# A change to a kernel

A Trainium2 kernel in raw Bass. Each change is traced through the code before it is run; then its result is given, and at the end why.

## The inputs

From the reference program:

~~~python
D_MODEL = 1024
BATCH = 1
SEQ = 512
DEPTH = 2
CHUNK = 64
QBLOCK = 128
EPS = 1e-6
ADA_STD = 0.2
D_FF = 4 * D_MODEL
MIX_A = D_MODEL // 2
POOL_WINDOWS = (2, 4, 8, 16)
POOL_GROUPS = len(POOL_WINDOWS)
POOL_CH = MIX_A // POOL_GROUPS
MIX_B = D_MODEL - MIX_A
SSM_GROUP = 16
SSM_GROUPS = MIX_B // SSM_GROUP
SSM_STATE = 64
DT_MIN = 1e-3
DT_MAX = 1e-1
HEAD_DIM = 64
C_HEADS = (D_MODEL // 2) // HEAD_DIM
D_HEADS = (D_MODEL // 2) // HEAD_DIM
C_W = C_HEADS * HEAD_DIM
D_W = D_HEADS * HEAD_DIM
IDX_HEADS = 8
IDX_DIM = 64
IDX_SCALE = (IDX_HEADS ** -0.5) * (IDX_DIM ** -0.5)
TOPK_MAX = 256
IN_CD_WIDTHS = (C_W, C_W, C_W, IDX_HEADS * IDX_DIM, IDX_DIM, IDX_HEADS, D_W, D_W, D_W)
IN_CD = sum(IN_CD_WIDTHS)
N_EVEN = (DEPTH + 1) // 2
N_ODD = DEPTH // 2
kernel_name = "hybrid_pool_s5_dsa_stickbreak_trunk"
_drawn_inputs = setup_inputs
def setup_inputs(seed: int = 0) -> dict:
    key = jax.random.key(seed)
    ks = jax.random.split(key, 26)
    f32 = jnp.float32
    nrm = lambda k, shape, s: jax.random.normal(k, shape, f32) * s
    D = D_MODEL
    G, P, C = SSM_GROUPS, SSM_STATE, SSM_GROUP
    return {
        "x": nrm(ks[0], (BATCH, SEQ, D), 1.0),
        "c": nrm(ks[1], (BATCH, D), 1.0),
        "norm_g": 1.0 + nrm(ks[2], (DEPTH, 2, D), 0.1),
        "ada_w": nrm(ks[3], (DEPTH, 2, D, 3 * D), ADA_STD * D ** -0.5),
        "ada_b": nrm(ks[4], (DEPTH, 2, 3 * D), 0.01),
        "mlp_w1": nrm(ks[5], (DEPTH, D, D_FF), D ** -0.5),
        "mlp_w2": nrm(ks[6], (DEPTH, D_FF, D), D_FF ** -0.5),
        "ab_w_in": nrm(ks[7], (N_EVEN, D, MIX_A + MIX_B), D ** -0.5),
        "ab_w_out": nrm(ks[8], (N_EVEN, MIX_A + MIX_B, D), (MIX_A + MIX_B) ** -0.5),
        "pool_w": nrm(ks[9], (N_EVEN, POOL_GROUPS, POOL_CH, POOL_CH), POOL_CH ** -0.5),
        "pool_scale": 1.0 + nrm(ks[10], (N_EVEN, MIX_A), 0.1),
        "ssm_lam_re": -0.5 + nrm(ks[11], (N_EVEN, G, P), 0.01),
        "ssm_lam_im": jnp.pi * jnp.arange(P, dtype=f32) + nrm(ks[12], (N_EVEN, G, P), 0.01),
        "ssm_log_dt": jax.random.uniform(ks[13], (N_EVEN, G), f32, math.log(DT_MIN), math.log(DT_MAX)),
        "ssm_b_re": nrm(ks[14], (N_EVEN, G, P, C), (2 * C) ** -0.5),
        "ssm_b_im": nrm(ks[15], (N_EVEN, G, P, C), (2 * C) ** -0.5),
        "ssm_c_re": nrm(ks[16], (N_EVEN, G, C, P), (2 * P) ** -0.5),
        "ssm_c_im": nrm(ks[17], (N_EVEN, G, C, P), (2 * P) ** -0.5),
        "ssm_d": nrm(ks[18], (N_EVEN, MIX_B), 1.0),
        "glu_w": nrm(ks[19], (N_EVEN, MIX_B, MIX_B), MIX_B ** -0.5),
        "glu_b": nrm(ks[20], (N_EVEN, MIX_B), 0.01),
        "cd_w_in": nrm(ks[21], (N_ODD, D, IN_CD), D ** -0.5),
        "cd_w_out": nrm(ks[22], (N_ODD, C_W + D_W, D), (C_W + D_W) ** -0.5),
        "final_g": 1.0 + nrm(ks[23], (D,), 0.1),
    }
def setup_inputs(seed=0):
    import zlib
    import numpy as np
    out = dict(_drawn_inputs(seed))
    spreads = {}
    factors = {'ssm_lam_re': 64.0,
     'ssm_b_re': 3.076,
     'ssm_b_im': 3.373,
     'ssm_c_re': 3.248,
     'ssm_c_im': 3.056,
     'glu_b': 25.979}
    for name, (base, spread) in spreads.items():
        noise = np.random.default_rng([zlib.crc32(name.encode()), seed]).standard_normal(out[name].shape)
        drawn = base * np.exp(spread * noise) if base else spread * noise
        out[name] = __import__('jax').numpy.asarray(drawn.astype(out[name].dtype))
    for name, factor in factors.items():
        out[name] = (out[name] * factor).astype(out[name].dtype)
    return out
~~~

## The kernel

This version passes the check below. Parts that the changes do not touch are left out, as marked.

~~~python
import math
import concourse.bass as bass
from concourse import mybir
ALU = mybir.AluOpType
ACT = mybir.ActivationFunctionType
F32 = mybir.dt.float32
F32R = mybir.dt.float32r
I32 = mybir.dt.int32
AX_X = mybir.AxisListType.X
P = 128
D = 1024
L = 512
KC = D // P
NB = L // P
FF = 4 * D
SQ = KC - 1
SLOT = 256
QUARTERS = 4
QT = FF // QUARTERS // P
EPS = 1e-6
CHUNK = 64
HALF = D // 2
G, S, C = 32, 64, 16
RUN = P // C
NRUN = L // RUN
GT = G // 2
WINDOWS = (2, 4, 8, 16)
PAD = 16
H, HD = 8, 64
TOPK = 128
IDX_SCALE = (8 ** -0.5) * (64 ** -0.5)
SLOPES = [2.0 ** (-8.0 * (h + 1) / H) for h in range(H)]
UNSEEN = -1.0e30
TAKEN = -3.0e38
FAR = 1.0e30
ADA_Q = 3 * D // 4
ADA_RING = 3
ADA_FIRST = 10
def trunk(nc, x, c, norm_g, ada_w, ada_b, mlp_w1, mlp_w2, ab_w_in, ab_w_out, pool_w, pool_scale,
          ssm_lam_re, ssm_lam_im, ssm_log_dt, ssm_b_re, ssm_b_im, ssm_c_re, ssm_c_im, ssm_d,
          glu_w, glu_b, cd_w_in, cd_w_out, final_g, out):
    cursor = [(nc.sbuf_base + 63) // 64 * 64]
    def place(name, shape, dt=F32, offset=None):
        size = 4 * math.prod(shape[1:])
        if offset is None:
            offset = cursor[0]
            cursor[0] += (size + 31) // 32 * 32
        return nc.alloc_sbuf_tensor_at(name, shape, dt, offset=offset)
    xT = place("xT", [P, KC, L])
    h_at = cursor[0]
# ... lines 51 to 77 left out
    def lay(at, name, shape, dt=F32):
        t = place(name, shape, dt, offset=at[0])
        at[0] += (4 * math.prod(shape[1:]) + 31) // 32 * 32
        return t
    ada_first = place("ada_first", [P, ADA_FIRST, ADA_Q], F32, offset=w_at)
    at = [h_at]
# ... lines 84 to 92 left out
    at = [arena]
    f_at = arena
# ... lines 95 to 97 left out
    g_re = lay(at, "g_re", [P, GT, RUN + 1, C])
    g_ni = lay(at, "g_ni", [P, GT, RUN + 1, C])
    toep = lay(at, "toep", [P, G, P])
    e_at = at[0]
    e_re = lay(at, "e_re", [P, GT, P])
    e_im = lay(at, "e_im", [P, GT, P])
    u_at = at[0]
    u_run = lay(at, "u_run", [P, G, NRUN])
    rot_c = lay(at, "rot_c", [P, GT, NRUN])
    rot_s = lay(at, "rot_s", [P, GT, NRUN])
    assert at[0] <= nc.sbuf_usable_end, (at[0], nc.sbuf_usable_end)
    at = [f_at]
    ub = lay(at, "ub", [P, 4, RUN, NRUN])
    kr = place("kr", [2 * C, GT, P], F32, offset=at[0])
    ua = lay(at, "ua", [P, 4, L + PAD])
    at = [f_at]
    b_re = lay(at, "b_re", [P, GT, 2, NRUN])
    b_im = place("b_im", [P, GT, 2, NRUN], F32, offset=h_at + 4 * KC * L + 2 * KC * L)
    y_act = place("y_act", [P, 4, L], F32, offset=f_at)
    at = [e_at]
    s_re = lay(at, "s_re", [P, GT, NRUN])
    s_im = lay(at, "s_im", [P, GT, NRUN])
    s_t1 = lay(at, "s_t1", [P, GT, NRUN])
    s_t2 = lay(at, "s_t2", [P, GT, NRUN])
    sq_x = place("sq_x", [P, 4, L], F32, offset=e_at + 8192)
    f_tmp = place("f_tmp", [P, GT, RUN, C], F32, offset=e_at)
    y_run = place("y_run", [P, G, NRUN], F32, offset=e_at)
    at = [e_at]
    yg_hi = lay(at, "yg_hi", [P, 4, L], F32R)
    yg_lo = lay(at, "yg_lo", [P, 4, L], F32R)
    y_t = place("y_t", [P, 4, L], F32, offset=u_at)
    gate_t = place("gate_t", [P, 4, L], F32, offset=u_at)
    cat_f = place("cat_f", [P, 4, L], F32, offset=u_at + 8192)
    at = [u_at]
    pw_re = lay(at, "pw_re", [P, GT, RUN + 1])
    pw_im = lay(at, "pw_im", [P, GT, RUN + 1])
    pw_ni = lay(at, "pw_ni", [P, GT, RUN + 1])
    cb = [lay(at, f"cb{i}", [P, GT, C]) for i in range(2)]
    bb = [lay(at, f"bb{i}", [P, GT, C]) for i in range(2)]
    assert at[0] <= u_at + 8192
    at = [u_at + 8192]
# ... lines 139 to 144 left out
    at = [arena]
# ... lines 146 to 149 left out
    at = [arena]
# ... lines 151 to 162 left out
    at = [idx_at]
# ... lines 164 to 172 left out
    def probs(step, i):
        if step % 2:
            return probs_b[:, p_at[i]:p_at[i] + (i + 1) * P]
        return work[i][:, 0:(i + 1) * P]
    y_out = place("y_out", [P, NB, D], F32, offset=arena)
    psum = nc.alloc_psum_tensor("psum", [P, 8 * L], F32)
    bank = [psum[:, i * L:(i + 1) * L] for i in range(8)]
    u_dram = nc.dram_tensor("u_scratch", (HALF, L), F32, kind="Internal").ap()
    y_dram = nc.dram_tensor("y_scratch", (HALF, L), F32, kind="Internal").ap()
    def sem(name):
        return nc.alloc_semaphore(name)
    def cols(w, c0, n=SLOT):
        return w.rearrange("(k p) n -> p k n", p=P)[:, :, c0:c0 + n]
    slots = []
    AB_IN = len(slots)
    slots += [cols(ab_w_in[0], c0) for c0 in (HALF, HALF + SLOT, 0, SLOT)]
    GLU = len(slots)
    slots += [glu_w[0].rearrange("(k p) n -> p k n", p=P)]
    AB_OUT = len(slots)
    slots += [cols(ab_w_out[0], c0) for c0 in range(0, D, SLOT)]
    MLP = [len(slots)]
    slots += [None] * (8 * QUARTERS)
    CD_IN = len(slots)
    CD = dict(qc=0, kc=512, vc=1024, qi=1536, ki=2048, wi=2112, qd=2120, kd=2632, vd=3144)
# ... lines 197 to 199 left out
        for half in range(1 if name == "ki" else 2):
            cd_slots.append((name, half))
            slots.append(None if name == "ki" else cols(cd_w_in[0], CD[name] + half * SLOT))
    KI = CD_IN + cd_slots.index(("ki", 0))
    CD_OUT = len(slots)
# ... lines 205 to 207 left out
    NSLOT = len(slots)
    INDEX = [(i, h) for i in range(1, NB) for h in range(8)]
    INDEX_GROUP = 4
    index_first = CD_IN + cd_slots.index(("qd", 0))
    def index_group(n, r):
        at_ = 2 * (n - index_first) + r
        if at_ < 0:
            return range(0)
        return range(min(at_ * INDEX_GROUP, len(INDEX)), min((at_ + 1) * INDEX_GROUP, len(INDEX)))
# ... lines 217 to 226 left out
    first_tile, drains = [], []
# ... lines 228 to 238 left out
    tile_done = sem("tile_done")
# ... lines 240 to 287 left out
    u_out = sem("u_out")
# ... lines 289 to 292 left out
    x_squared = sem("x_squared")
    sq_ready = sem("sq_ready")
    u_in = sem("u_in")
    ua_pad = sem("ua_pad")
    pooled = sem("pooled")
    pool_ps = sem("pool_ps")
    inj_ps = sem("inj_ps")
    inj_read = sem("inj_read")
    states = sem("states")
    y_ps = sem("y_ps")
    y_copied = sem("y_copied")
    y_out_s = [sem(f"y_out{i}") for i in range(2)]
    y_in = [sem(f"y_in{i}") for i in range(2)]
    gelu_hi = sem("gelu_hi")
    gelu_lo = sem("gelu_lo")
    cat_mid = sem("cat_mid")
    cat_hi = sem("cat_hi")
    cat_ready = sem("cat_ready")
    l1_consts = sem("l1_consts")
    wi_ps = sem("wi_ps")
    wi_ready = sem("wi_ready")
    idx_ps = sem("idx_ps")
    idx_rel = sem("idx_rel")
    idx_acc = sem("idx_acc")
    dsel_ready = sem("dsel_ready")
# ... lines 318 to 339 left out
    out_done = sem("out_done")
    def w1_src(layer, q, i):
        return mlp_w1[layer].rearrange("(k p) n -> p k n", p=P)[
            :, :, bass.ds(q * (FF // QUARTERS) + i * SLOT, SLOT)]
    def w2_src(layer, q, i):
        v = mlp_w2[layer].rearrange("(k p) n -> p k n", p=P)
        return v[:, bass.ds(q * QT, QT), i * SLOT:(i + 1) * SLOT]
    ADA_STEPS = 8 * 4
    ADA_EARLY = 8 * 3
    ADA_PE = 8
    def ada_src(a, qt, k):
        return ada_w[a // 2, a % 2, k * P:(k + 1) * P, bass.ds(qt * ADA_Q, ADA_Q)]
    block = nc.Block()
    block.__enter__()
    @block.sync
    def _(sp):
        def rows(v):
            return v.rearrange("(r c) -> r c", c=P)
        sp.dma_start(raw_b[16:32, :], ssm_lam_re[0].rearrange("(t g) p -> t (g p)", g=2)).then_inc(small_in, 16)
        sp.dma_start(raw_b[32:48, :], ssm_lam_im[0].rearrange("(t g) p -> t (g p)", g=2)).then_inc(small_in, 16)
        sp.dma_start(raw_b[0:8, :], rows(final_g)).then_inc(small_in, 16)
        sp.dma_start(raw_b[8:12, :], rows(pool_scale[0])).then_inc(small_in, 16)
        sp.dma_start(raw_b[12:16, :], rows(glu_b[0])).then_inc(small_in, 16)
        def load(n, src, q=None):
            if n >= 2:
                sp.wait_ge(lo_ready, n - 1 + (0 if q is None else 8 * q))
            dst = raw[n % 2][:, :, :]
            if n == GLU:
                dst = dst.rearrange("p a b -> p (a b)").rearrange("p (k n) -> p k n", k=4)
            sp.dma_start(dst, src).then_inc(raw_in[n % 2], 16)
# ... lines 370 to 382 left out
        ada_next = [0]
        def more_ada(count):
            for _ in range(count):
                load_ada(ada_next[0])
                ada_next[0] += 1
# ... lines 388 to 396 left out
        for m in range(RUN):
            for g2 in range(2):
                sp.dma_start(
                    toep[m * C:(m + 1) * C, :, :].rearrange("c (t g) n -> c g t n", g=2)[
                        :, g2, :, (RUN - 1 - m) * C:],
                    kr[g2 * C:(g2 + 1) * C, :, 0:(m + 1) * C]).then_inc(toep_in, 16)
        load(3, slots[3])
        more_ada(ADA_RING)
# ... lines 405 to 416 left out
        def quarter(layer, q):
            n0 = MLP[layer]
            for i in range(8):
                load(n0 + i, w1_src(layer, q, i) if i < 4 else w2_src(layer, q, i - 4), q)
                if layer == 0:
                    for e in (2 * i, 2 * i + 1):
                        sp.wait_ge(ada_used, 2 * ADA_STEPS - ADA_PE - 16 + e + 1 + 16 * q)
                        sp.dma_start(ada_l1_ring[:, e, :], ada_src(2 + e // 8, q, e % 8))\
                          .then_inc(ada_l1[i], 16)
# ... lines 426 to 443 left out
    def _(pool):
        def own(ins):
            pool_n[0] += 1
            ins.then_inc(pool_own, 1)
        def settle():
            pool.wait_ge(pool_own, pool_n[0])
# ... lines 450 to 456 left out
        pool.tensor_copy(recip[:, :], small[:, 0:PAD].bitcast(I32)).then_inc(consts, 1)
        pool.memset(toep[:, :, :], 0.0).then_inc(toep_zero, 1)
        squares = [0]
        def square_tile(k, wait):
            wait()
            if squares[0]:
                pool.wait_ge(sumsq_ready, squares[0])
            if k == 0:
                ins = pool.tensor_tensor(sumsq[:, :], xT[:, k, :], xT[:, k, :], ALU.mult)
            else:
                own(pool.tensor_tensor(work[3][:, 0:L], xT[:, k, :], xT[:, k, :], ALU.mult))
                settle()
                ins = pool.tensor_tensor(sumsq[:, :], sumsq[:, :], work[3][:, 0:L], ALU.add)
            ins.then_inc(sumsq_ready, 1)
            squares[0] += 1
        pool.wait_ge(powers, 1)
        pool.wait_ge(c_ready, 1)
        def bc(c_t):
            return c_t[:, :, :].unsqueeze(2).to_broadcast([P, GT, RUN + 1, C])
        def bp(p_t):
            return p_t[:, :, :].unsqueeze(3).to_broadcast([P, GT, RUN + 1, C])
        def tt(o, a, b, op):
            own(pool.tensor_tensor(o, a, b, op))
            settle()
# ... lines 481 to 488 left out
        def normalise():
            norms[0] += 1
            pool.wait_ge(rstd_ready, norms[0])
            for k in range(KC):
                if k >= 2:
                    pool.wait_ge(h_ready, 8 * (norms[0] - 1) + k - 1)
                pool.tensor_tensor(work[k % 2][:, 0:L], xT[:, k, :], rstd[:, :], ALU.mult)\
                    .then_inc(xn_ready, 1)
# ... lines 497 to 501 left out
        for ct in range(4):
            pool.wait_ge(act_drain, drains[first_tile[AB_IN + 2] + ct][1])
            if ct:
                pool.wait_ge(pooled, ct)
            u = ua[:, ct, :]
            src, step = u, 1
            for r in range(ct + 1):
                settle()
                dst = work[r % 2][:, :]
                own(pool.tensor_tensor(dst[:, PAD:], src[:, PAD:], src[:, PAD - step:PAD + L - step],
                                       ALU.add))
                src, step = dst, 2 * step
            win = WINDOWS[ct]
            settle()
            own(pool.tensor_tensor(src[:, PAD:PAD + win], src[:, PAD:PAD + win], recip[:, 0:win],
                                   ALU.mult))
            own(pool.tensor_scalar(src[:, PAD + win:], src[:, PAD + win:], 1.0 / win, None, ALU.mult))
            settle()
            pool.tensor_tensor(u[:, PAD:], src[:, PAD:], u[:, PAD:], ALU.subtract).then_inc(pooled, 1)
        for k in range(SQ):
            d = drains[first_tile[AB_OUT] + k]
            square_tile(k, lambda: pool.wait_ge(dve_drain, d[1]))
        normalise()
        def quarter(layer, q):
            t0 = first_tile[MLP[layer]]
            base_sq, base_own = squares[0], pool_n[0]
            for i in range(8):
                if i >= 4:
                    for r in range(2):
                        k = (i - 4) * 2 + r
                        if k == SQ:
                            continue
# ... lines 534 to 537 left out
                        else:
# ... lines 539 to 541 left out
                            ins = pool.tensor_tensor(sumsq[:, :], sumsq[:, :], work[3][:, 0:L], ALU.add)
                        ins.then_inc(sumsq_ready, 1)
        def mlp(layer):
            with pool.Fori(0, QUARTERS) as q:
                quarter(layer, q)
            squares[0] += SQ * QUARTERS
            pool_n[0] += (SQ - 1) * QUARTERS
        mlp(0)
        pool.wait_ge(tile_done, first_tile[CD_IN])
        own(pool.memset(tri[:, :], 1.0))
        own(pool.iota(dist[:, :].bitcast(I32), pattern=[[-1, L]], base=L - P, channel_multiplier=1))
        settle()
        own(pool.affine_select(out=tri[:, :], in_=tri[:, :], compare_op=ALU.is_ge, fill=0.0,
                               base=0, pattern=[[-1, P]], channel_multiplier=1))
# ... lines 556 to 558 left out
        def keep_causal(buf, j, signal):
            v = buf[:, z_at[j]:z_at[j] + P]
            ins = pool.affine_select(out=v, in_=v, compare_op=ALU.is_gt, fill=0.0, base=0,
                                     pattern=[[1, P]], channel_multiplier=-1)
            ins.then_inc(signal, 1)
        for step in range(H + 1):
            if step >= 1:
# ... lines 566 to 578 left out
    def _(act):
        def own(ins):
            act_n[0] += 1
            ins.then_inc(act_own, 1)
        def settle():
            act.wait_ge(act_own, act_n[0])
        def rows(v):
            return v.rearrange("(r c) -> r c", c=P)
# ... lines 587 to 599 left out
        def prep(n, q=None):
            m, over = n, 0
            if q is not None:
                over = q
            act.wait_ge(raw_in[n % 2], landed[n] + 64 * over)
            if n >= 2:
                act.wait_ge(tile_done, first_tile[n - 1] + 16 * over)
            w = 2 * HD + 8 if n == KI else SLOT
            act.activation(w_hi[n % 2][:, :, 0:w], raw[n % 2][:, :, 0:w], ACT.Copy).then_inc(hi_ready, 1)
# ... lines 609 to 622 left out
        def norm_rstd(last_tile=None):
            norms[0] += 1
            if last_tile is not None:
                act.wait_ge(dve_drain, drains[last_tile][1])
                act.activation(work[2][:, 0:L], xT[:, KC - 1, :], ACT.Square).then_inc(last_square, 1)
            act.wait_ge(norm_sum, norms[0])
            own(act.activation(rstd[:, :], bank[6], ACT.Ln, scale=1.0 / D, bias=eps_t[:, 0:1]))
            settle()
            act.activation(rstd[:, :], rstd[:, :], ACT.Exp, scale=-0.5).then_inc(rstd_ready, 1)
        def modulate(a):
            act.wait_ge(mods_ready, a + 1)
            for k in range(KC):
                act.wait_ge(xn_ready, 8 * a + k + 1)
                act.activation(h_hi[:, k, :], work[k % 2][:, 0:L], ACT.Identity,
                               scale=mods[:, a, 8 + k:9 + k], bias=mods[:, a, k:k + 1]).then_inc(hh_ready, 1)
        norm_rstd()
        for i in range(8):
            act.wait_ge(mats_ps, i + 1)
            dst = (e_re, e_im)[i // 4][:, (i % 4) * 4:(i % 4) * 4 + 4, :]
            act.activation(dst.rearrange("p t n -> p (t n)"), bank[4 + i % 2], ACT.Copy).then_inc(mats_out, 1)
        for i in range(8, 12):
            act.wait_ge(mats_ps, i + 1)
            t = (i - 8) * 4
            act.activation(kr[:, t:t + 4, :].rearrange("p t n -> p (t n)"), bank[4 + i % 2][0:2 * C, :],
                           ACT.Copy).then_inc(mats_out, 1)
        act.wait_ge(ada_used_pe, ADA_PE)
        act.wait_ge(ada_used, ADA_EARLY - ADA_PE)
        prep(0)
        modulate(0)
        def copy_tile(t, dst, src=None, **kw):
            act.wait_ge(tile_done, t + 1)
            act.activation(dst, bank[t % 4] if src is None else src, ACT.Copy, **kw).then_inc(act_drain, 1)
        def u_by_runs():
            act.wait_ge(u_out, 16 * 4)
            act.wait_ge(kr_ready, 1)
            for m in range(RUN):
                j = RUN - 1 - m
                act.dma_start(u_run[m * C:(m + 1) * C, :, :],
                              u_dram.rearrange("(g c) t -> c g t", c=C)[:, :, j * NRUN:(j + 1) * NRUN])\
                   .then_inc(u_in, 16)
        for n in range(AB_IN, GLU):
# ... lines 664 to 666 left out
            for r in range(2):
                t = first_tile[n] + r
                if n < AB_IN + 2:
                    ct = 2 * (n - AB_IN) + r
                    copy_tile(t, ub[:, ct, :, :], bank[t % 4].rearrange("p (k j) -> p j k", j=RUN))
                    act.wait_ge(act_drain, drains[t][1])
                    act.dma_start(u_dram[ct * P:(ct + 1) * P, :],
                                  ub[:, ct, :, :].rearrange("p j k -> p (j k)")).then_inc(u_out, 16)
                else:
                    act.wait_ge(toep_in, 16 * 2 * RUN)
                    copy_tile(t, ua[:, 2 * (n - AB_IN - 2) + r, PAD:])
        prep(AB_OUT)
        for half in range(2):
            for b in (2 * half, 2 * half + 1):
                act.wait_ge(y_ps, b + 1)
                act.activation(y_run[:, b * 8:b * 8 + 8, :].rearrange("p g k -> p (g k)"), bank[b],
                               ACT.Copy).then_inc(y_copied, 1)
            act.wait_ge(y_copied, 2 * half + 2)
            g0 = half * G // 2
            for i in range(RUN):
                act.dma_start(
                    y_dram.rearrange("(g c) t -> c g t", c=C)[:, g0:g0 + G // 2, i * NRUN:(i + 1) * NRUN],
                    y_run[i * C:(i + 1) * C, g0:g0 + G // 2, :]).then_inc(y_out_s[half], 16)
        for ct in range(4):
            if ct % 2 == 0:
                act.wait_ge(y_out_s[ct // 2], 16 * RUN)
            act.dma_start(y_t[:, ct, :], y_dram[ct * P:(ct + 1) * P, :]).then_inc(y_in[ct // 2], 16)
        for ct in range(4):
            act.wait_ge(y_in[ct // 2], 16 * 2)
            own(act.activation(y_act[:, ct, :], y_t[:, ct, :], ACT.Gelu_apprx_tanh))
            settle()
            act.activation(yg_hi[:, ct, :], y_act[:, ct, :], ACT.Copy).then_inc(gelu_hi, 1)
        for g in range(4):
            act.wait_ge(pool_ps, g + 1)
            act.activation(h_hi[:, g, :], bank[4 + g], ACT.Identity, scale=pb[:, 16 + g:17 + g])\
               .then_inc(cat_hi, 1)
        for m in range(4):
            t = first_tile[GLU] + m
            act.wait_ge(tile_done, t + 1)
            act.activation(gate_t[:, m, :], bank[t % 4], ACT.Sigmoid, bias=pb[:, 20 + m:21 + m])\
               .then_inc(act_drain, 1)
        for m in range(4):
            act.wait_ge(cat_mid, m + 1)
            act.activation(h_hi[:, 4 + m, :], cat_f[:, m, :], ACT.Copy).then_inc(cat_hi, 1)
        for n in range(AB_OUT, MLP[0]):
            prep(n + 1)
        norm_rstd(first_tile[MLP[0]] - 1)
        modulate(1)
        def quarter(layer, q, last=False):
            n0, t0 = MLP[layer], first_tile[MLP[layer]]
            a0 = 32 * layer
            for i in range(8):
                if not (last and i == 7):
                    prep(n0 + i + 1, q)
                if i < 4:
                    for r in range(2):
                        t = 2 * i + r
                        act.wait_ge(tile_done, t0 + t + 1 + 16 * q)
                        if t >= 2:
                            act.wait_ge(a_ready, a0 + t - 1 + 8 * q)
# ... lines 727 to 735 left out
        def index_relu(group):
            for cnt in group:
                i, h = INDEX[cnt]
                act.wait_ge(idx_ps, cnt + 1)
                if cnt >= 2:
                    act.wait_ge(idx_acc, cnt - 1)
                act.activation(work[cnt % 2][:, 0:(i + 1) * P], bank[4 + cnt % 4][:, 0:(i + 1) * P],
                               ACT.Relu).then_inc(idx_rel, 1)
        for j, (name, half) in enumerate(cd_slots):
# ... lines 745 to 754 left out
            else:
                dst = qi_t if name == "qi" else qk[name]
                for r in range(2):
                    copy_tile(t0 + r, dst[:, 2 * half + r, :], scale=HD ** -0.5 if name in ("qd", "qc") else 1.0)
                    if n == index_first and r == 0:
                        act.wait_ge(wi_ps, 1)
                        act.activation(wi_t[:, :, :].rearrange("p b h -> p (b h)"), bank[7][:, 0:NB * 8],
                                       ACT.Copy).then_inc(wi_ready, 1)
                    index_relu(index_group(n, r))
        def out_hi(pair):
            for tile, b, signal in ((pair, 7, oc_ps), (4 + pair, 6, o_ps)):
                act.wait_ge(signal, 2 * pair + 2)
                act.activation(h_hi[:, tile, :], bank[b], ACT.Copy).then_inc(cat_hi, 1)
# ... lines 768 to 819 left out
    def _(dve):
        def own(ins):
            dve_n[0] += 1
            ins.then_inc(dve_own, 1)
        def settle():
            dve.wait_ge(dve_own, dve_n[0])
        def tt(o, a, b, op):
            own(dve.tensor_tensor(o, a, b, op))
            settle()
        def ts(o, a, s1, s2, op0, op1=ALU.bypass):
            own(dve.tensor_scalar(o, a, s1, s2, op0, op1))
            settle()
        def stt(o, a, s1, b, op0, op1):
            own(dve.scalar_tensor_tensor(out=o, in0=a, scalar=s1, in1=b, op0=op0, op1=op1))
            settle()
# ... lines 835 to 853 left out
        def ada_steps(count):
            for _ in range(count):
                ada_step()
# ... lines 857 to 874 left out
        DT, LRDT, TH, RED, MAG, MAG8, SIN, SINH, COS, AR, AI, DEN, RD, X1, X2, ZR, ZI, K_, CU, SU, \
            RC, RS = (0, 1, 2, 3, 4, 5, 6, 7, 8, 9, 10, 11, 12, 13, 14, 15, 16, 17, 18, 19, 20, 21)
        def v(i):
            return sm[:, i, :]
        lr, li = pb[:, 24:40], pb[:, 40:56]
        M, A, SB = ALU.mult, ALU.add, ALU.subtract
# ... lines 881 to 940 left out
        def ada_collect_early():
            n = 6 * ADA_EARLY // 8
            dve.wait_ge(ada_sum, ADA_EARLY // 8)
            dve.tensor_tensor(mods[:, 0, 0:n], bank[7][:, 0:n], pa[:, 32:32 + n], A)\
               .then_inc(mods_part, ADA_EARLY // 8)
        def ada_collect(u):
            a, qt = u // 4, u % 4
            dve.wait_ge(ada_sum, u + 1)
            dve.tensor_tensor(mods[:, a, qt * 6:qt * 6 + 6], bank[7][:, 0:6],
                              pa[:, 32 + a * 24 + qt * 6:32 + a * 24 + qt * 6 + 6], A)\
               .then_inc(mods_part, 1)
        def ada_scale(a, parts):
            dve.wait_ge(mods_part, parts)
            dve.scalar_tensor_tensor(out=mods[:, a, 8:16], in0=mods[:, a, 8:16], scalar=1.0,
                                     in1=pa[:, a * 8:a * 8 + 8], op0=A, op1=M).then_inc(mods_ready, 1)
            dve.wait_ge(mods_ready, a + 1)
        def ada_gate(a, parts):
            dve.wait_ge(mods_part, parts)
            own(dve.tensor_scalar(mods[:, a, 16:24], mods[:, a, 16:24], 1.0, None, A))
            settle()
# ... lines 961 to 976 left out
        def fb(b):
            return b[:, :, :].unsqueeze(2).to_broadcast([P, GT, RUN, C])
        def fp(p):
            return p[:, :, 0:RUN].unsqueeze(3).to_broadcast([P, GT, RUN, C])
# ... lines 981 to 992 left out
        def prep(n, q=None):
            dve.wait_ge(hi_ready, n + 1 + (0 if q is None else 8 * q))
            w = 2 * HD + 8 if n == KI else SLOT
            dve.tensor_tensor(w_lo[n % 2][:, :, 0:w], raw[n % 2][:, :, 0:w],
                              w_hi[n % 2][:, :, 0:w].bitcast(F32), SB).then_inc(lo_ready, 1)
        prep(0)
        def modulate(a):
            for k in range(KC):
                dve.wait_ge(xn_ready, 8 * a + k + 1)
                own(dve.tensor_scalar(work[2 + k % 2][:, 0:L], work[k % 2][:, 0:L],
                                      mods[:, a, 8 + k:9 + k], mods[:, a, k:k + 1], M, A))
                settle()
                dve.wait_ge(hh_ready, 8 * a + k + 1)
                dve.tensor_tensor(h_lo[:, k, :], work[2 + k % 2][:, 0:L], h_hi[:, k, :].bitcast(F32), SB)\
                   .then_inc(h_ready, 1)
# ... lines 1008 to 1019 left out
        def double():
            tt(v(X1), v(CU), v(CU), M)
            tt(v(X2), v(SU), v(SU), M)
            tt(v(SU), v(CU), v(SU), M)
            ts(v(SU), v(SU), 2.0, None, M)
            tt(v(CU), v(X1), v(X2), SB)
# ... lines 1026 to 1028 left out
        keep = small
# ... lines 1030 to 1045 left out
            tt(rot_s[:, :, m:2 * m], x1, x2, A)
            if 2 * m < NRUN:
                double()
            m *= 2
            if m == 4:
                prep(2)
        prep(3)
        dve.wait_ge(toep_in, 16 * 2 * RUN)
        own(dve.memset(ua[:, :, 0:PAD], 0.0))
        settle()
        dve.sem_inc(ua_pad, 1)
        ada_steps(8)
        def flat(t):
            return t[:, :, :].rearrange("p t k -> p (t k)")
        xr, xi = psum[:, 4 * L:6 * L], psum[:, 6 * L:8 * L]
        dve.wait_ge(u_out, 64)
        own(dve.memset(b_re[:, :, :, :], 0.0))
        dve.wait_ge(inj_ps, 1)
        tt(flat(s_re), xr, flat(rot_c), M)
        tt(flat(s_t1), xi, flat(rot_s), M)
        tt(flat(s_im), xi, flat(rot_c), M)
        tt(flat(s_t2), xr, flat(rot_s), M)
        dve.sem_inc(inj_read, 1)
        tt(flat(s_re), flat(s_re), flat(s_t1), A)
        tt(flat(s_im), flat(s_im), flat(s_t2), SB)
        for s_ in (s_re, s_im):
            for t in range(GT):
                own(dve.tensor_tensor_scan(s_[:, t, :], keep[:, 16 + t:17 + t].to_broadcast([P, NRUN]),
                                           s_[:, t, :], 0.0, M, A))
        settle()
        dve.wait_ge(tile_done, first_tile[GLU])
        own(dve.memset(b_im[:, :, :, :], 0.0))
        def to_blocks(b, op, last=False):
            for g2 in range(2):
                part = slice(S * g2, S * g2 + S)
                ins = dve.tensor_tensor(b[part, :, g2, 1:], s_t1[part, :, 0:NRUN - 1],
                                        s_t2[part, :, 0:NRUN - 1], op)
                if last and g2 == 1:
                    ins.then_inc(states, 1)
                else:
                    own(ins)
            if not last:
                settle()
        tt(flat(s_t1), flat(s_re), flat(rot_c), M)
        tt(flat(s_t2), flat(s_im), flat(rot_s), M)
        to_blocks(b_re, SB)
        tt(flat(s_t1), flat(s_re), flat(rot_s), M)
        tt(flat(s_t2), flat(s_im), flat(rot_c), M)
        to_blocks(b_im, A, last=True)
        ada_collect(3)
        ada_gate(0, 4)
        ada_steps(8)
        prep(GLU)
        ada_steps(4)
        ada_collect(4)
        ada_steps(2)
        for ct in range(4):
            dve.wait_ge(gelu_hi, ct + 1)
            dve.tensor_tensor(yg_lo[:, ct, :], y_act[:, ct, :], yg_hi[:, ct, :].bitcast(F32), SB)\
               .then_inc(gelu_lo, 1)
        for g in range(4):
            dve.wait_ge(cat_hi, g + 1)
            dve.scalar_tensor_tensor(out=h_lo[:, g, :], in0=bank[4 + g], scalar=pb[:, 16 + g:17 + g],
                                     in1=h_hi[:, g, :].bitcast(F32), op0=M, op1=SB).then_inc(cat_ready, 1)
        prep(AB_OUT)
        ada_steps(6)
        for m in range(4):
            dve.wait_ge(act_drain, drains[first_tile[GLU] + m][1])
            dve.tensor_tensor(cat_f[:, m, :].rearrange("p (k j) -> p j k", j=RUN),
                              gate_t[:, m, :].rearrange("p (j k) -> p j k", j=RUN),
# ... lines 1116 to 1121 left out
        def residual(t, k, a, q=None):
            over = 0 if q is None else q
            dve.wait_ge(tile_done, t + 1 + 16 * over)
            dve.scalar_tensor_tensor(out=xT[:, k, :], in0=bank[t % 4], scalar=mods[:, a, 16 + k:17 + k],
                                     in1=xT[:, k, :], op0=M, op1=A).then_inc(dve_drain, 1)
# ... lines 1127 to 1140 left out
        modulate(1)
        def quarter(layer, q, last=False):
            n0, t0 = MLP[layer], first_tile[MLP[layer]]
            a0 = 32 * layer
            for i in range(8):
                if not (last and i == 7):
                    prep(n0 + i + 1, q)
                if layer == 0:
                    for r in range(2):
# ... lines 1150 to 1155 left out
                        else:
                            dve.wait_ge(ada_used, 2 * ADA_STEPS - ADA_PE + e + 16 * q)
                            ins = dve.scalar_tensor_tensor(out=ada_acc[:, :], in0=src,
                                                           scalar=pb[:, k:k + 1], in1=ada_acc[:, :],
                                                           op0=M, op1=A)
                        ins.then_inc(ada_used, 1)
                for r in range(2):
                    t = 2 * i + r
# ... lines 1164 to 1189 left out
        def block_score(i):
            return score[:, sc_at[i]:sc_at[i] + (i + 1) * P]
# ... lines 1192 to 1210 left out
        def take_round(i):
            own(dve.max(out=top8, in_=block_score(i)))
            settle()
            own(dve.match_replace(out=block_score(i), in_to_replace=top8, in_values=block_score(i),
                                  imm_value=TAKEN))
            settle()
# ... lines 1217 to 1230 left out
        for j, (name, half) in enumerate(cd_slots):
# ... lines 1232 to 1241 left out
        def out_lo(pair):
            for r, (tile, b) in enumerate(((pair, 7), (4 + pair, 6))):
                dve.wait_ge(cat_hi, 8 + 2 * pair + r + 1)
                dve.tensor_tensor(h_lo[:, tile, :], bank[b], h_hi[:, tile, :].bitcast(F32), SB)\
                   .then_inc(cat_ready, 1)
        def softplus_sum(head):
            dve.wait_ge(z_soft, head + 1)
            dve.scalar_tensor_tensor(out=sp_sb[head % 2][:, :], in0=z_sb[head % 2][:, :], scalar=0.0,
                                     in1=sp_sb[head % 2][:, :], op0=ALU.max, op1=A).then_inc(sp_diag, 1)
# ... lines 1251 to 1305 left out
    def _(pe):
        def mm(o, lhsT, rhs, start, stop, **kw):
            return nc.tensor.matmul(o, lhsT, rhs, start=start, stop=stop, **kw)
        def transpose(o, in_):
            n = in_.shape[0]
            return nc.tensor.transpose(o, in_, ident[0:n, 0:n])
        def product(o, w, x_, first, last):
            (w_h, w_l), (x_h, x_l) = w, x_
            mm(o, w_h, x_h, first, False)
            mm(o, w_h, x_l, False, False)
            return mm(o, w_l, x_h, False, last)
# ... lines 1317 to 1330 left out
        def x_squares(k):
            if k == 0:
                pe.wait_ge(c_ready, 1)
            pe.wait_ge(x_squared, k + 1)
            mm(bank[6], ones[:, :], sq_x[:, k % 4, :], k == 0, k == KC - 1)\
                .then_inc(norm_sum if k == KC - 1 else norm_part, 1)
        def ada_early(e):
            pe.wait_ge(ada_in0[e % ADA_FIRST], 16 * (e // ADA_FIRST + 1))
            for j in range(6):
                o = bank[7][:, e // 8 * 6 + j:e // 8 * 6 + j + 1]
                last = mm(o, ada_first[:, e % ADA_FIRST, j * P:(j + 1) * P], pb[:, e % 8:e % 8 + 1],
                          e == 0 and j == 0, e == ADA_PE - 1 and j == 5, skip_group_check=True)
            last.then_inc(ada_used_pe, 1)
            if e == ADA_PE - 1:
                pe.wait_ge(ada_used_pe, ADA_PE)
                pe.sem_inc(ada_sum, 1)
# ... lines 1347 to 1358 left out
        def ada_sums(value, unit, q=None):
            early = unit < ADA_EARLY // 8
            if not early:
                pe.wait_ge(mods_part, unit)
            pe.wait_ge(ada_used, value - ADA_PE)
            acc = ada_acc_b if q is None and unit in (2, 5) else ada_acc
            c0 = 6 * unit if early else 0
            for j in range(6):
                last = mm(bank[7][:, c0 + j:c0 + j + 1], acc[:, j * P:(j + 1) * P], ones[:, 0:1], True, True)
            last.then_inc(ada_sum, 1)
        norms = [1]
        def norm(value):
            pe.wait_ge(sumsq_ready, value)
            pe.wait_ge(rstd_ready, norms[0])
            mm(bank[6], ones[:, :], sumsq[:, :], True, False)
            pe.wait_ge(last_square, norms[0])
            mm(bank[6], ones[:, :], work[2][:, 0:L], False, True).then_inc(norm_sum, 1)
            norms[0] += 1
        for e in range(4, ADA_PE):
# ... lines 1378 to 1401 left out
        def slot_ready(n, q=None):
            pe.wait_ge(lo_ready, n + 1 + (0 if q is None else 8 * q))
        def tile_free(t, q=None):
            if t >= 4:
                by_dve, count = drains[t - 4]
                pe.wait_ge(dve_drain if by_dve else act_drain, count + (0 if q is None else 8 * q))
        def weight(n, k, c0, w=P):
            return w_hi[n % 2][:, k, c0:c0 + w], w_lo[n % 2][:, k, c0:c0 + w]
        def h(k, c0=0, w=L):
            return h_hi[:, k, c0:c0 + w], h_lo[:, k, c0:c0 + w]
        def tile(n, t, r, q=None, moving=h):
            tile_free(t, q)
            for k in range(8):
                last = product(bank[t % 4], weight(n, k, r * P), moving(k), k == 0, k == 7)
            last.then_inc(tile_done, 1)
        def first_tiles(n, t, ready, value, q=None, moving=h):
            for r in range(2):
                tile_free(t + r, q)
            for k in range(8):
                pe.wait_ge(ready, value(k))
                for r in range(2):
                    last = product(bank[(t + r) % 4], weight(n, k, r * P), moving(k), k == 0, k == 7)
                    if k == 7:
                        last.then_inc(tile_done, 1)
        def plain_slots(n0, count, ready, base):
            for n in range(n0, n0 + count):
                slot_ready(n)
                if n == n0:
                    first_tiles(n, first_tile[n], ready, lambda k: base + k + 1)
                else:
                    for r in range(2):
                        tile(n, first_tile[n] + r, r)
        def injections():
            pe.wait_ge(u_in, 16 * RUN)
            pe.wait_ge(mods_part, 3)
            for g in range(G):
                t, p0 = g // 2, S * (g % 2)
                for e_, b0 in ((e_re, 4), (e_im, 6)):
                    o = bank[b0 + t // 8][p0:p0 + S, (t % 8) * NRUN:(t % 8 + 1) * NRUN]
                    last = mm(o, e_[:, t, p0:p0 + S], u_run[:, g, :], True, True)
            last.then_inc(inj_ps, 1)
        plain_slots(AB_IN, 3, h_ready, 0)
        injections()
        plain_slots(AB_IN + 3, 1, h_ready, 0)
        pe.wait_ge(toep_in, 16 * 2 * RUN)
        pe.wait_ge(act_drain, drains[first_tile[GLU] - 1][1])
        def y_at(g, count=1):
            return bank[g // 8][:, (g % 8) * NRUN:(g % 8 + count) * NRUN]
        for g in range(G):
            mm(y_at(g), toep[:, g, :], u_run[:, g, :], g % 8 == 0, False, skip_group_check=True)
        pe.wait_ge(inj_read, 1)
        ada_sums(8 * 4, 3)
        pe.wait_ge(states, 1)
        for t in range(GT):
            for g_, b_ in ((g_re, b_re), (g_ni, b_im)):
                last = mm(y_at(2 * t, 2), g_[:, t, 1:, :].rearrange("p m c -> p (m c)"),
                          b_[:, t, :, :].rearrange("p g k -> p (g k)"),
                          False, g_ is g_ni and t % 4 == 3, skip_group_check=True)
            if t % 4 == 3:
                last.then_inc(y_ps, 1)
        ada_sums(8 * 5, 4)
        pe.wait_ge(poolw_in, 16)
        for g in range(4):
            pe.wait_ge(pooled, g + 1)
            if g == 3:
                pe.wait_ge(mods_part, 5)
            mm(bank[4 + g], pool_w_t[:, g, :], ua[:, g, PAD:], True, True).then_inc(pool_ps, 1)
        slot_ready(GLU)
        pe.wait_ge(y_copied, 4)
        glu_h = w_hi[GLU % 2][:, :, :].rearrange("p a b -> p (a b)").rearrange("p (k n) -> p k n", k=4)
        glu_l = w_lo[GLU % 2][:, :, :].rearrange("p a b -> p (a b)").rearrange("p (k n) -> p k n", k=4)
        t = first_tile[GLU]
        for m in range(4):
            tile_free(t + m)
        for k in range(4):
            pe.wait_ge(gelu_lo, k + 1)
            for m in range(4):
# ... lines 1479 to 1481 left out
                if k == 3:
                    last.then_inc(tile_done, 1)
        pe.wait_ge(cat_ready, 4)
        ada_sums(8 * 6, 5)
# ... lines 1486 to 1496 left out
        def a(k):
            return a_hi[:, k, :], a_lo[:, k, :]
# ... lines 1499 to 1516 left out
        def index_products(group):
            for cnt in group:
                i, hh = INDEX[cnt]
                if cnt == 3:
                    pe.wait_ge(wi_ready, 1)
                if cnt >= 4:
                    pe.wait_ge(idx_rel, cnt - 3)
                p0 = HD * (hh % 2)
                mm(bank[4 + cnt % 4][:, 0:(i + 1) * P], qi_t[p0:p0 + HD, hh // 2, i * P:(i + 1) * P],
                   ki_t[p0:p0 + HD, 0:(i + 1) * P], True, True).then_inc(idx_ps, 1)
        for j, (name, half) in enumerate(cd_slots):
            n = CD_IN + j
# ... lines 1529 to 1555 left out
        def dsa_cat(pair):
            return 8 + 2 * pair + 1
        def stick_cat(pair):
            return 8 + 2 * pair + 2
# ... lines 1560 to 1629 left out
INPUTS = ["x", "c", "norm_g", "ada_w", "ada_b", "mlp_w1", "mlp_w2", "ab_w_in", "ab_w_out", "pool_w",
          "pool_scale", "ssm_lam_re", "ssm_lam_im", "ssm_log_dt", "ssm_b_re", "ssm_b_im", "ssm_c_re",
          "ssm_c_im", "ssm_d", "glu_w", "glu_b", "cd_w_in", "cd_w_out", "final_g"]
def kernel(**inputs):
# ... lines 1634 to 1638 left out
    for name in INPUTS:
        a = np.ascontiguousarray(inputs[name])
        arrays[f"in_{name}"] = a
        args.append(nc.dram_tensor(f"in_{name}", a.shape, mybir.dt.from_np(a.dtype),
                                   kind="ExternalInput").ap())
    out = nc.dram_tensor("out", (1, L, D), F32, kind="ExternalOutput")
# ... lines 1645 to 1648 left out
~~~

## The check

Each version is built for the chip and then run in the instruction-level simulator with its race detector on. The run must end, and the outputs must be finite and agree with the reference within bounds. A version can fail by a data race, a semaphore race, a deadlock, NaN or inf, wrong values, a read of memory that it has not written, or a refusal by the build. The simulator fills memory that was never written with NaN and refuses most reads of bytes that still belong to an earlier tile. The race detector takes semaphore waits and drains, with what follows from them, as order. Queue order serves between TensorE's matmuls and transposes, except in the row-tile case below; on another engine it does not order a compute instruction's write after an earlier compute instruction's read, whatever the distance. It also counts as data races, when nothing orders them, two engines on one PSUM bank and 32-partition quadrant, reads included; two matmuls from different row tiles of one tiling mode into one bank and quadrant; and two Pool instructions in which different Q7 cores both read or both write the same 16 partitions, the cores being counted from each operand's start partition. A wait on an engine's compute instruction covers its earlier compute instructions. Most reads of SBUF or PSUM bytes last written under another tensor's name are refused, padding included.

## Change 1, to the kernel above

~~~diff
--- before.py
+++ after.py
@@ -111,8 +111,7 @@
     kr = place("kr", [2 * C, GT, P], F32, offset=at[0])
     ua = lay(at, "ua", [P, 4, L + PAD])
     at = [f_at]
-    b_re = lay(at, "b_re", [P, GT, 2, NRUN])
-    b_im = place("b_im", [P, GT, 2, NRUN], F32, offset=h_at + 4 * KC * L + 2 * KC * L)
+    y_run = place("y_run", [P, G, NRUN], F32, offset=f_at)
     y_act = place("y_act", [P, 4, L], F32, offset=f_at)
     at = [e_at]
     s_re = lay(at, "s_re", [P, GT, NRUN])
@@ -121,7 +120,6 @@
     s_t2 = lay(at, "s_t2", [P, GT, NRUN])
     sq_x = place("sq_x", [P, 4, L], F32, offset=e_at + 8192)
     f_tmp = place("f_tmp", [P, GT, RUN, C], F32, offset=e_at)
-    y_run = place("y_run", [P, G, NRUN], F32, offset=e_at)
     at = [e_at]
     yg_hi = lay(at, "yg_hi", [P, 4, L], F32R)
     yg_lo = lay(at, "yg_lo", [P, 4, L], F32R)
@@ -349,6 +347,9 @@
     ADA_PE = 8
     def ada_src(a, qt, k):
         return ada_w[a // 2, a % 2, k * P:(k + 1) * P, bass.ds(qt * ADA_Q, ADA_Q)]
+    def y_rows(half, i):
+        return y_dram.rearrange("(g c) t -> c g t", c=C)[
+            :, half * GT:(half + 1) * GT, i * NRUN:(i + 1) * NRUN]
     block = nc.Block()
     block.__enter__()
     @block.sync
@@ -518,6 +519,14 @@
             own(pool.tensor_scalar(src[:, PAD + win:], src[:, PAD + win:], 1.0 / win, None, ALU.mult))
             settle()
             pool.tensor_tensor(u[:, PAD:], src[:, PAD:], u[:, PAD:], ALU.subtract).then_inc(pooled, 1)
+        for half in range(2):
+            pool.wait_ge(y_copied, 2 * half + 2)
+            for i in range(1, RUN, 2):
+                pool.dma_start(y_rows(half, i), y_run[i * C:(i + 1) * C, half * GT:(half + 1) * GT, :])\
+                    .then_inc(y_out_s[half], 16)
+            pool.wait_ge(y_out_s[half], 16 * RUN)
+            for ct in (2 * half, 2 * half + 1):
+                pool.dma_start(y_t[:, ct, :], y_dram[ct * P:(ct + 1) * P, :]).then_inc(y_in[half], 16)
         for k in range(SQ):
             d = drains[first_tile[AB_OUT] + k]
             square_tile(k, lambda: pool.wait_ge(dve_drain, d[1]))
@@ -682,15 +691,11 @@
                 act.activation(y_run[:, b * 8:b * 8 + 8, :].rearrange("p g k -> p (g k)"), bank[b],
                                ACT.Copy).then_inc(y_copied, 1)
             act.wait_ge(y_copied, 2 * half + 2)
-            g0 = half * G // 2
-            for i in range(RUN):
-                act.dma_start(
-                    y_dram.rearrange("(g c) t -> c g t", c=C)[:, g0:g0 + G // 2, i * NRUN:(i + 1) * NRUN],
-                    y_run[i * C:(i + 1) * C, g0:g0 + G // 2, :]).then_inc(y_out_s[half], 16)
-        for ct in range(4):
-            if ct % 2 == 0:
-                act.wait_ge(y_out_s[ct // 2], 16 * RUN)
-            act.dma_start(y_t[:, ct, :], y_dram[ct * P:(ct + 1) * P, :]).then_inc(y_in[ct // 2], 16)
+            for i in range(0, RUN, 2):
+                act.dma_start(y_rows(half, i), y_run[i * C:(i + 1) * C, half * GT:(half + 1) * GT, :])\
+                   .then_inc(y_out_s[half], 16)
+        act.preload_act_table(ACT.Gelu_apprx_tanh)
+        act.wait_ge(states, 2)
         for ct in range(4):
             act.wait_ge(y_in[ct // 2], 16 * 2)
             own(act.activation(y_act[:, ct, :], y_t[:, ct, :], ACT.Gelu_apprx_tanh))
@@ -1055,43 +1060,31 @@
         settle()
         dve.sem_inc(ua_pad, 1)
         ada_steps(8)
-        def flat(t):
-            return t[:, :, :].rearrange("p t k -> p (t k)")
-        xr, xi = psum[:, 4 * L:6 * L], psum[:, 6 * L:8 * L]
-        dve.wait_ge(u_out, 64)
-        own(dve.memset(b_re[:, :, :, :], 0.0))
+        def chain(half):
+            def flat(t):
+                return t[:, half * GT // 2:(half + 1) * GT // 2, :].rearrange("p t k -> p (t k)")
+            xr, xi = bank[4 + half], bank[6 + half]
+            tt(flat(s_re), xr, flat(rot_c), M)
+            tt(flat(s_t1), xi, flat(rot_s), M)
+            tt(flat(s_im), xi, flat(rot_c), M)
+            tt(flat(s_t2), xr, flat(rot_s), M)
+            dve.sem_inc(inj_read, 1)
+            tt(flat(s_re), flat(s_re), flat(s_t1), A)
+            tt(flat(s_im), flat(s_im), flat(s_t2), SB)
+            for s_ in (s_re, s_im):
+                for t in range(half * GT // 2, (half + 1) * GT // 2):
+                    own(dve.tensor_tensor_scan(s_[:, t, :], keep[:, 16 + t:17 + t].to_broadcast([P, NRUN]),
+                                               s_[:, t, :], 0.0, M, A))
+            settle()
+            own(dve.tensor_tensor(flat(s_t1), flat(s_re), flat(rot_c), M))
+            tt(flat(s_t2), flat(s_im), flat(rot_s), M)
+            tt(flat(s_t1), flat(s_t1), flat(s_t2), SB)
+            own(dve.tensor_tensor(flat(s_re), flat(s_re), flat(rot_s), M))
+            tt(flat(s_im), flat(s_im), flat(rot_c), M)
+            dve.tensor_tensor(flat(s_t2), flat(s_re), flat(s_im), A).then_inc(states, 1)
         dve.wait_ge(inj_ps, 1)
-        tt(flat(s_re), xr, flat(rot_c), M)
-        tt(flat(s_t1), xi, flat(rot_s), M)
-        tt(flat(s_im), xi, flat(rot_c), M)
-        tt(flat(s_t2), xr, flat(rot_s), M)
-        dve.sem_inc(inj_read, 1)
-        tt(flat(s_re), flat(s_re), flat(s_t1), A)
-        tt(flat(s_im), flat(s_im), flat(s_t2), SB)
-        for s_ in (s_re, s_im):
-            for t in range(GT):
-                own(dve.tensor_tensor_scan(s_[:, t, :], keep[:, 16 + t:17 + t].to_broadcast([P, NRUN]),
-                                           s_[:, t, :], 0.0, M, A))
-        settle()
-        dve.wait_ge(tile_done, first_tile[GLU])
-        own(dve.memset(b_im[:, :, :, :], 0.0))
-        def to_blocks(b, op, last=False):
-            for g2 in range(2):
-                part = slice(S * g2, S * g2 + S)
-                ins = dve.tensor_tensor(b[part, :, g2, 1:], s_t1[part, :, 0:NRUN - 1],
-                                        s_t2[part, :, 0:NRUN - 1], op)
-                if last and g2 == 1:
-                    ins.then_inc(states, 1)
-                else:
-                    own(ins)
-            if not last:
-                settle()
-        tt(flat(s_t1), flat(s_re), flat(rot_c), M)
-        tt(flat(s_t2), flat(s_im), flat(rot_s), M)
-        to_blocks(b_re, SB)
-        tt(flat(s_t1), flat(s_re), flat(rot_s), M)
-        tt(flat(s_t2), flat(s_im), flat(rot_c), M)
-        to_blocks(b_im, A, last=True)
+        for half in range(2):
+            chain(half)
         ada_collect(3)
         ada_gate(0, 4)
         ada_steps(8)
@@ -1449,16 +1442,24 @@
             return bank[g // 8][:, (g % 8) * NRUN:(g % 8 + count) * NRUN]
         for g in range(G):
             mm(y_at(g), toep[:, g, :], u_run[:, g, :], g % 8 == 0, False, skip_group_check=True)
-        pe.wait_ge(inj_read, 1)
-        ada_sums(8 * 4, 3)
-        pe.wait_ge(states, 1)
-        for t in range(GT):
-            for g_, b_ in ((g_re, b_re), (g_ni, b_im)):
-                last = mm(y_at(2 * t, 2), g_[:, t, 1:, :].rearrange("p m c -> p (m c)"),
-                          b_[:, t, :, :].rearrange("p g k -> p (g k)"),
-                          False, g_ is g_ni and t % 4 == 3, skip_group_check=True)
-            if t % 4 == 3:
-                last.then_inc(y_ps, 1)
+        def state_outputs(t, g2, last_of_bank):
+            part = slice(S * g2, S * g2 + S)
+            for g_, b_ in ((g_re, s_t1), (g_ni, s_t2)):
+                last_ = mm(bank[t // 4][:, (t % 4 * 2 + g2) * NRUN + 1:(t % 4 * 2 + g2 + 1) * NRUN],
+                           g_[part, t, 1:, :].rearrange("p m c -> p (m c)"), b_[part, t, 0:NRUN - 1],
+                           False, last_of_bank and g_ is g_ni, skip_group_check=True)
+            return last_
+        for half in range(2):
+            pe.wait_ge(states, half + 1)
+            for j in range(4):
+                t = half * GT // 2 + j
+                for t_, g2 in ((t, 0), (t + 4, 1), (t, 1), (t + 4, 0)):
+                    last = state_outputs(t_, g2, j == 3 and (t_, g2) in ((t, 1), (t + 4, 0)))
+                    if j == 3 and (t_, g2) in ((t, 1), (t + 4, 0)):
+                        last.then_inc(y_ps, 1)
+            if half == 0:
+                pe.wait_ge(inj_read, 2)
+                ada_sums(8 * 4, 3)
         ada_sums(8 * 5, 4)
         pe.wait_ge(poolw_in, 16)
         for g in range(4):
~~~

### Trace

1. Hunks in order.
- Layout: `b_re`, `b_im` removed; `y_run` moves from `e_at` to `f_at`, sharing bytes with `ub`, `y_act`.
- New helper `y_rows(half, i)` on `y_dram`.
- Pool: waits `y_copied`, issues the odd-`i` stores on `y_out_s[half]`, waits 128, issues the `y_t` loads on `y_in[half]`.
- ACT: even-`i` stores only, `y_t` loads removed, `preload_act_table`, `wait_ge(states, 2)`.
- DVE: `chain(half)` on banks 4+half and 6+half; `inj_read` and `states` now reach 2; results in `s_t1`, `s_t2`; waits on `u_out` and `tile_done` removed with the memsets.
- PE: `state_outputs` with 64-partition operands into banks 0–3; `ada_sums(32, 3)` moved behind `inj_read >= 2`.

2. Sizes. `y_run` is 32·64·4 = 8192 B per partition, equal to `ub` (4·8·64·4) and `y_act` (4·512·4). `kr`/`ua` start at `f_at + 8192`, so they are clear. `rot_c` lies at `u_at + 8192`, clear of `y_t`.

3. Does `y_run` overwrite `ub` too early? The `ub` stores increment `u_out`; `u_by_runs` waits `u_out >= 64` before the `u_in` loads; PE waits `u_in` in `injections()`, and ACT's copy waits `y_ps`. That chain replaces the removed `dve.wait_ge(u_out, 64)`.

4. Row tiles in `state_outputs`. `g2 = 0` reads partitions 0–63, `g2 = 1` partitions 64–127; each output covers 128 partitions (`m c` = 8·16) and 63 columns. These are two row tiles of one tiling mode. Each call issues two matmuls (re, ni). Half 0:
- j=0: (0,0) bank 0, columns 1..63, rows 0; (4,1) bank 1, 65..127, rows 64; (0,1) bank 0, 65..127, rows 64; (4,0) bank 1, 1..63, rows 0.
- j=1: (1,0) bank 0, 129..191, rows 0; (5,1) bank 1; (1,1) bank 0; (5,0) bank 1.
- j=3: (3,0) bank 0, 385..447; (7,1) bank 1, 449..511; (3,1) bank 0, `y_ps` 1; (7,0) bank 1, `y_ps` 2.
Half 1 repeats this for t = 8..15 on banks 2 and 3, `y_ps` 3 and 4.

5. What orders (0,0) on rows 0 against (0,1) on rows 64, both writing bank 0 on all four quadrants? The only PE wait in the loop is `pe.wait_ge(states, half + 1)`, before j=0. No semaphore is incremented and waited between them; the `y_ps` increments are waited by ACT only. Two matmuls (4,1) into bank 1 lie between them, and where the row tile switches between neighbours, the bank switches too: (0,0)→(4,1) is bank 0→1, (0,1)→(4,0) is bank 0→1. The interleave therefore separates conflicting pairs by distance only. The Trainium skill, "PSUM — Partial Sum Buffer", states that different row tiles may not access one bank at once and that software must synchronise them, disjoint columns notwithstanding. The check states that queue order does not serve across row tiles and counts two such matmuls into one bank and quadrant as a race. The pair (0,0)/(0,1) meets every term of that rule: a data race on bank 0, on every schedule. (4,1)/(4,0) repeats it on bank 1.

6. Against the earlier `toep` matmuls: those use all 128 rows, a different tiling mode from the 64-row ones, so the "one tiling mode" rule names only the pairs of step 5. `index_products` uses `p0 = HD * (hh % 2)` with `bank[4 + cnt % 4]`: a bank always gets the same parity, with `idx_rel` waits; it gives no precedent for mixing row tiles in one bank.

7. Accumulation values. The `toep` matmul has start at `g % 8 == 0`, clearing the bank's bits, then each g writes its 64 columns and sets them. The state matmuls add at column `g·64 + 1..63` with g = 2t+g2, bank t//4 = g//8, from `b_[part, t, 0:63]`: the same shift as the old `b[part, :, g2, 1:]`. `s_t1` = re·c − im·s, `s_t2` = re·s + im·c, matching `to_blocks(b_re, SB)` and `to_blocks(b_im, A)`. Values agree.

8. DVE banks. Injection of t goes to `bank[b0 + t // 8]`, so half 0 reads banks 4 and 6, half 1 banks 5 and 7, 512 columns each, matching `flat` of 8·64. `ada_sums` writes bank 7 after `inj_read >= 2`, raised after the settled fourth `tt` of half 1. `ada_collect(3)` follows chain 1 and waits `ada_sum`; PE reaches `ada_sums` after half 0, needing only `inj_read` 2, which chain 1 raises with no PE wait: no cycle. The pool matmuls into banks 4–7 come later on PE than that wait.

9. DVE neighbours. `own(s_t1 = s_re·rot_c)` is settled by the next `tt`; `own(s_re = s_re·rot_s)` follows the settle of `s_t1 − s_t2`, and is settled by `tt(s_im…)`. The final write of `s_t2` follows the settled read. Chain 1 touches t = 8..15 while PE reads t = 0..7: disjoint bytes.

10. `y_t` overlays `u_run`. Pool's load waits `y_copied >= 2`, behind `y_ps` 2, which covers all earlier `toep` matmuls reading `u_run`. `y_out_s[half]`: four ACT plus four Pool stores = 128 = `16 * RUN`; the full count is waited.

11. `y_act` now overlays `y_run`. For ct=0, ACT waits `y_in[0] >= 32`, which implies `y_out_s[0]` complete only. `y_act[:, 0, :]` is bytes 0–2047, `[:, 1, :]` 2048–4095: `y_run` g = 0..15, half 0. ct=2,3 cover 4096–8191, half 1, behind `y_in[1]` and so `y_out_s[1]`. Each half's readers have finished first.

12. `yg_hi` covers `e_at` 0–8191 (`s_re`, `s_im`), last read by DVE; `act.wait_ge(states, 2)` closes it. `yg_lo` overlays `s_t1`, `s_t2`, read by PE: DVE waits `gelu_hi`, and ACT's gelu follows its `y_ps >= 4` wait, the last state matmul. Closed.

13. Two unknowns: `y_out_s` is now incremented by both SWDGE and HWDGE queues, and `preload_act_table` is a new builder call. The Trainium skill does not say whether the build refuses either; no verdict rests on them. `ada_step` is partly left out.

14. Weighing. Step 5 is certain on every schedule and is met at the first `state_outputs` trip, before any of the new DMAs run. The aliasing suspicions of steps 3, 10, 11 and 12 close on printed waits. A build refusal from step 13 is possible but unsupported by any printed line; a pass would require the detector to accept the bank interleave as order, which the stated rule does not. The forecast is a data race between row tiles in PSUM bank 0.

Verdict before the run: it fails with a data race (chance of passing: 17 in 100).

### Result

The version failed with a data race.

~~~text
PsumBankConflict: PSUM bank conflict (core 0): PE WRITE(psum) and the earlier PE WRITE(psum) both use PSUM bank 0, partitions 0-31, and nothing orders them: the earlier instruction is PE instruction #466 and engine PE is only synchronized with PE instructions through #432. PSUM collision: two Tensor Engine matmuls from different row tiles (stationary operands at SBUF partitions 0 and 64, tiling mode 64x128) write the same PSUM bank quadrant (partitions 0-127 and 0-127) without ordering. The PE array runs different row tiles of one tiling mode concurrently; on trn2 this is NRT error 1004 (PSUM_COLLISION) at 4 or more fp32 columns per matmul and silently wrong sums at 1-2 columns.
Prior Instruction I-4929 :  PE Matmult out=[dt.float32@psum_set+1:[[4096, 128], [1, 63]]] in=[dt.float32@s_t2_106_set:[[1024, 64], [1, 63]], dt.float32@g_ni_91_set+16:[[2304, 64], [1, 128]]] start_tensor_calc=False stop_tensor_calc=False tile_size=(64, 128) tile_position=(0, 0) 
Current Instruction I-4932 :  PE Matmult out=[dt.float32@psum_set+65:[[4096, 128], [1, 63]]] in=[dt.float32@s_t1_105_set+65536:[[1024, 64], [1, 63]], dt.float32@g_re_90_set+147472:[[2304, 64], [1, 128]]] start_tensor_calc=False stop_tensor_calc=False tile_size=(64, 128) tile_position=(64, 0) 
~~~

## Trying a fix

Step 5 found it: I-4929 (`s_t2`, rows 0, columns 1..63) and I-4932 (`s_t1`, rows 64, columns 65..127) share bank 0, PE being synchronized only through #432. Banks 1, 2 and 3 repeat it. A counted wait must separate each bank's two row tiles.

~~~diff
--- before.py
+++ after.py
@@ -299,4 +299,5 @@
     states = sem("states")
     y_ps = sem("y_ps")
+    y_tiles = sem("y_tiles")
     y_copied = sem("y_copied")
     y_out_s = [sem(f"y_out{i}") for i in range(2)]
@@ -1452,10 +1453,14 @@
         for half in range(2):
             pe.wait_ge(states, half + 1)
-            for j in range(4):
-                t = half * GT // 2 + j
-                for t_, g2 in ((t, 0), (t + 4, 1), (t, 1), (t + 4, 0)):
-                    last = state_outputs(t_, g2, j == 3 and (t_, g2) in ((t, 1), (t + 4, 0)))
-                    if j == 3 and (t_, g2) in ((t, 1), (t + 4, 0)):
-                        last.then_inc(y_ps, 1)
+            for cross in range(2):
+                for j in range(4):
+                    t = half * GT // 2 + j
+                    for t_, g2 in ((t, cross), (t + 4, 1 - cross)):
+                        last = state_outputs(t_, g2, cross == 1 and j == 3)
+                        if cross == 1 and j == 3:
+                            last.then_inc(y_ps, 1)
+                if cross == 0:
+                    last.then_inc(y_tiles, 1)
+                    pe.wait_ge(y_tiles, half + 1)
             if half == 0:
                 pe.wait_ge(inj_read, 2)
~~~

Each phase gives a bank one row tile, and the wait on the phase's last matmul covers all its earlier ones before the tiles swap. `y_tiles` reaches 1 and 2, each raised by PE before its own wait, so no deadlock arises. `y_ps` still reaches 4 in bank order. The remaining risks are one more semaphore and a hidden fault in the new DMA split or aliases, whose printed waits close; a pass is likely. Chance of passing: 82 in 100.

The patched version stopped with an error in the simulator.

~~~text
RuntimeError: Attempt to update semaphore #185 y_out0 in software dma but it must start at 0 and instead its value is 64
~~~

### A second try, on top of the first

The row-tile fault of the first try is gone; another one that it hid now shows. The message names semaphore #185, `y_out0`, which is `y_out_s[0]`: its value is 64 where a software DMA requires 0. In half 0, ACT's stores `for i in range(0, RUN, 2)` raise it by 4 · 16 = 64, and then Pool's odd-`i` stores, which are software DMAs, name the same semaphore. The change's added Pool line `.then_inc(y_out_s[half], 16)` set this off, and half 1 repeats it on `y_out_s[1]`. A repair must keep ACT's and Pool's increments on separate semaphores. `y_in[half]` is raised by Pool alone in the printed code, so it can count Pool's four stores, 64, then its two loads, 96. Pool must wait for 64 on both semaphores before loading, and ACT for 96. No semaphore is added.

~~~diff
--- before.py
+++ after.py
@@ -525,6 +525,7 @@
             for i in range(1, RUN, 2):
                 pool.dma_start(y_rows(half, i), y_run[i * C:(i + 1) * C, half * GT:(half + 1) * GT, :])\
-                    .then_inc(y_out_s[half], 16)
-            pool.wait_ge(y_out_s[half], 16 * RUN)
+                    .then_inc(y_in[half], 16)
+            pool.wait_ge(y_in[half], 16 * (RUN // 2))
+            pool.wait_ge(y_out_s[half], 16 * (RUN // 2))
             for ct in (2 * half, 2 * half + 1):
                 pool.dma_start(y_t[:, ct, :], y_dram[ct * P:(ct + 1) * P, :]).then_inc(y_in[half], 16)
@@ -699,5 +700,5 @@
         act.wait_ge(states, 2)
         for ct in range(4):
-            act.wait_ge(y_in[ct // 2], 16 * 2)
+            act.wait_ge(y_in[ct // 2], 16 * (RUN // 2 + 2))
             own(act.activation(y_act[:, ct, :], y_t[:, ct, :], ACT.Gelu_apprx_tanh))
             settle()
~~~

Each semaphore now has one issuing engine, and `y_in[half]` stands at 0 before Pool's first software DMA on it. Pool's two waits cover all eight stores of a half, and ACT's 96 covers its stores and loads, so the overlays of `y_run` by `y_act` and of `u_run` by `y_t` stay closed. The loads' increments follow Pool's own wait, so they cannot fill its count. A left-out wait on `y_in` or a later hidden fault remains possible, but a pass is likely. Chance of passing: 84 in 100.

The patched version passed the check.

The run confirms that the phase wait and the split counts, together, satisfy the check; the patched version was not run on a chip. It cures both faults: `y_tiles` orders the two row tiles of each bank, and Pool's DMAs no longer share ACT's semaphore. The wait gives up the overlap of each half's two phases on PE.

## Why change 1 failed

Step 5 gives the rule that decides the first fault; the check and the message state it too. In the passing kernel the state matmuls read all 128 partitions of `g_` and `b_`, so queue order served. At 63 columns per matmul, trn2 would raise error 1004 if the writes overlap (not run).

The second fault has its own rule. The Trainium skill, "DMA: Bandwidth & Descriptors", asks for a dedicated semaphore that is 0 at its first DMA use, and the simulator enforces the zero start for a software DMA. In the passing kernel ACT alone issued these DMAs, so no software DMA met a value that ACT had raised.

The trace in hindsight. Step 5 decided the first run, with the banks and row tiles of step 4. Step 5 calls the `states` wait the only PE wait in the loop; the loop also holds the `inj_read` wait and the waits in `ada_sums`, but these come after half 0's matmuls and before half 1's, so they order no pair within one bank. Step 8 is incomplete where it finds no cycle with PE needing only `inj_read` 2: `ada_sums(8 * 4, 3)` also waits `mods_part >= 3` and `ada_used >= 24`. The verdict did not rest on this. The `ada_used` count depends on `ada_step`, whose body is not printed at all, though step 13 calls it partly left out.

Step 13 raised the right doubt about `y_out_s` under both kinds of queue, but looked for a refusal by the build. The build accepted it, and `preload_act_table` too; the simulator refused the shared semaphore once the race was gone. Step 10 counted its 128 correctly, yet did not ask at what value Pool's first DMA would find it. Step 13 also left unused the guidance that a DMA semaphore is dedicated and starts at 0. The patched version keeps `preload_act_table` and passed.

To carry over. When a change splits a matmul into operands in different row tiles, here at partitions 0 and 64, list the PSUM bank each row tile writes. Check that no bank and quadrant gets two row tiles of one tiling mode without a semaphore wait or a drain between them; disjoint columns or matmuls placed in between do not order them. When a change shares DMAs between ACT and Pool, give each engine's DMAs their own semaphore, and check that Pool's is 0 at its first DMA, whatever else might raise it; a correct total is not enough.
